# A change to a kernel

A Trainium2 kernel in raw Bass. Each change is traced through the code before it is run; then its result is given, and at the end why.

## The inputs

From the reference program:

~~~python
D_MODEL = 1024
BATCH = 1
SEQ = 1024
DEPTH = 1
MIX_WIDTH = D_MODEL
HEAD_DIM = 64
ATT_WIDTH = MIX_WIDTH // 2
ATT_HEADS = ATT_WIDTH // HEAD_DIM
IDX_HEADS = 4
IDX_DIM = HEAD_DIM
TOPK_MAX = 256
Q_BLOCK = 128
ROPE_THETA = 10000.0
INDEXER_SCALE = (IDX_HEADS ** -0.5) * (IDX_DIM ** -0.5)
SSD_WIDTH = MIX_WIDTH - ATT_WIDTH
SSD_HEAD_DIM = 64
SSD_HEADS = SSD_WIDTH // SSD_HEAD_DIM
SSD_GROUPS = 2
D_STATE = 64
CONV_WIDTH = 4
CONV_CH = SSD_WIDTH + 2 * SSD_GROUPS * D_STATE
CHUNK = 128
N_GROUPS_MOE = 4
EXPERTS_PER_GROUP = 4
N_EXPERTS = N_GROUPS_MOE * EXPERTS_PER_GROUP
TOP_K_IN_GROUP = 2
EXPERT_FF = 256
ALPHA = (2 * DEPTH) ** 0.25
BETA = (8 * DEPTH) ** -0.25
LN_EPS = 1e-5
IN_SPLIT_SIZES = (ATT_WIDTH, HEAD_DIM, HEAD_DIM, IDX_HEADS * IDX_DIM, IDX_DIM, IDX_HEADS, SSD_WIDTH, CONV_CH, SSD_HEADS)
IN_WIDTH = sum(IN_SPLIT_SIZES)
IN_SPLIT_POINTS = tuple(int(v) for v in np.cumsum(IN_SPLIT_SIZES)[:-1])
DEPTH_2 = 2
GRID_W = 64
NA_WIN_H = 8
NA_WIN_W = 16
def setup_inputs(seed=0):
    out = dict(first_inputs(seed))
    for name, value in second_inputs(seed + 1).items():
        if name != "x":
            out[name + "_2"] = value
    return out
def setup_inputs(seed=0):
    import zlib
    import numpy as np
    out = dict(_drawn_inputs(seed))
    spreads = {}
    factors = {'b_route_group': 5.802, 'b_route_expert': 5.144, 'swa_sink_2': 8.0, 'mla_q_norm_2': 2.681}
    for name, (base, spread) in spreads.items():
        noise = np.random.default_rng([zlib.crc32(name.encode()), seed]).standard_normal(out[name].shape)
        drawn = base * np.exp(spread * noise) if base else spread * noise
        out[name] = jnp.asarray(drawn.astype(out[name].dtype))
    for name, factor in factors.items():
        out[name] = (out[name] * factor).astype(out[name].dtype)
    return out
~~~

## The kernel

This version passes the check below. Parts that the changes do not touch are left out, as marked.

~~~python
from contextlib import ExitStack
import numpy as np
import concourse.bass as bass
from concourse import mybir
F32 = mybir.dt.float32
F32R = mybir.dt.float32r
U32 = mybir.dt.uint32
U16 = mybir.dt.uint16
I16 = mybir.dt.int16
BF16 = mybir.dt.bfloat16
ALU = mybir.AluOpType
ACT = mybir.ActivationFunctionType
AX = mybir.AxisListType
P = 128
S = 1024
D = 1024
T = S // P
# ... lines 18 to 21 left out
HD = 64
# ... lines 23 to 25 left out
SSD_HEADS = 8
# ... lines 27 to 51 left out
QUERY_CHUNKS = (0, 1, 4, 5, 6)
# ... lines 53 to 60 left out
        self.before = None
# ... lines 62 to 71 left out
class Stage:
    def __init__(self, book, *names, meanwhile=(), drain=True):
        self.book = book
        self.drain = drain
        self.names = names + (("moved",) if meanwhile else ())
        self.meanwhile = meanwhile
    def __enter__(self):
        book = self.book
        nc = book.nc
        book.count += 1
        self.own = ExitStack()
        self.sems = [self.own.enter_context(nc.semaphore(f"{n}_{book.count}")) for n in self.names]
        self.opened = ExitStack()
        block = self.opened.enter_context(nc.Block(no_gpsimd_drain=not self.drain))
        old = runs_of(book.before.sems) if book.before else []
        @block.sync
        def _(sp):
            for some in old:
                sp.sem_clear(some)
            for to, what in self.meanwhile:
                sp.dma_start(to, what).then_inc(self.sems[-1], 16)
        self.block = block
        return (block, *(self.sems[:-1] if self.meanwhile else self.sems))
    def __exit__(self, kind, value, trace):
        if kind is not None:
            return False
        if self.meanwhile:
            @self.block.sync
            def _(sp):
                sp.wait_ge(self.sems[-1], 16 * len(self.meanwhile))
        self.opened.close()
        if self.book.before:
            self.book.before.own.close()
        self.book.before = self
        return False
# ... lines 107 to 109 left out
    def step(self, ins):
        ins.then_inc(self.sem, 1)
        self.n += 1
        self.eng.wait_ge(self.sem, self.n)
def tile(t, size=P):
    return slice(t * size, (t + 1) * size)
def spread(ap, shape):
    return ap.unsqueeze(len(shape) - 1).broadcast_to(shape)
def turn(book, ps, ident, rows, turned, width, gain=None, meanwhile=()):
# ... lines 119 to 121 left out
    with Stage(book, "turned_full", "read_by_act", "read_by_dve", meanwhile=meanwhile) as (block, full, by_act, by_dve):
# ... lines 123 to 135 left out
        def _(act):
            for g, (c, h) in enumerate(groups):
                if g % 2 == 0:
# ... lines 139 to 142 left out
                    else:
                        nc.scalar.activation(out, ps[:, g % 8, :], ACT.Copy, scale=gain[:, c:c + 1]).then_inc(by_act, 1)
# ... lines 145 to 155 left out
def turn_split(book, ps, ident, rows, high, low, width, gain=None):
    nc = book.nc
    groups = [(c, h) for c in range(width // P) for h in range(2)]
    with Stage(book, "turned_full", "high_ready", "low_ready") as (block, full, high_ready, low_ready):
        @block.tensor
        def _(pe):
            for g, (c, h) in enumerate(groups):
                if g >= 8:
                    pe.wait_ge(low_ready, g - 7)
# ... lines 165 to 168 left out
        def _(act):
            for g, (c, h) in enumerate(groups):
# ... lines 171 to 174 left out
                else:
                    nc.scalar.activation(out, ps[:, g % 8, :], ACT.Copy, scale=gain[:, c:c + 1]).then_inc(high_ready, 1)
        @block.vector
        def _(dve):
            for g, (c, h) in enumerate(groups):
# ... lines 180 to 182 left out
                if gain is None:
                    nc.vector.tensor_tensor(out, ps[:, g % 8, :], top, ALU.subtract).then_inc(low_ready, 1)
                else:
                    nc.vector.scalar_tensor_tensor(out=out, in0=ps[:, g % 8, :], scalar=gain[:, c:c + 1], in1=top,
                                                   op0=ALU.mult, op1=ALU.subtract).then_inc(low_ready, 1)
# ... lines 188 to 195 left out
    for _ in range(turns):
# ... lines 197 to 199 left out
def attend_pairs(book, ps, ident, pairs, scale, widest, tables=None, gated=None):
# ... lines 201 to 218 left out
    with ExitStack() as ctx, Stage(
# ... lines 220 to 223 left out
        sb = lambda name, shape: ctx.enter_context(nc.sbuf_tensor(f"{name}{book.count}", shape, F32))
# ... lines 225 to 340 left out
        def _(dve):
            chain = Chain(dve, steps)
            def maxima(p):
# ... lines 344 to 365 left out
                else:
                    nc.vector.tensor_scalar(less[:, p % 4, :], m, -scale, None, ALU.mult).then_inc(logits_ready, 1)
# ... lines 368 to 375 left out
            def write(p):
# ... lines 377 to 382 left out
                nc.vector.tensor_tensor(pair["out"].rearrange("p (h d) -> p h d", d=HD),
                                        ps[:, 7, tile(p % 2)].rearrange("p (h d) -> p h d", d=HD),
                                        spread(over[:, p % 2, :], [P, 2, HD]), ALU.mult).then_inc(written, 1)
# ... lines 386 to 408 left out
def attend_latent(book, ps, ident, q, k, v, mix, scale, meanwhile):
    nc = book.nc
    H, PAIRS = MLA_HEADS, MLA_HEADS // 2
    N = T * H
    with ExitStack() as ctx, Stage(
# ... lines 414 to 417 left out
        sb = lambda name, shape: ctx.enter_context(nc.sbuf_tensor(f"{name}{book.count}", shape, F32))
# ... lines 419 to 426 left out
        def _(pe):
# ... lines 428 to 436 left out
            def values(p):
# ... lines 438 to 441 left out
                for c in range(T):
                    for i in range(2):
                        h = (2 * p + i) % H
                        last = nc.tensor.matmul(ps[i * HD:(i + 1) * HD, 6, tile(p % 2)], v[:, c, h * HD:(h + 1) * HD],
                                                turned[:, (2 * p + i) % 4, tile(c)], start=(c == 0),
                                                stop=(c == T - 1), skip_group_check=True)
# ... lines 448 to 474 left out
        def _(act):
            def exponentials(n):
# ... lines 477 to 483 left out
                nc.scalar.activation(probs[:, n % 2, :], source, ACT.Exp, scale=scale, bias=less[:, n % 4:n % 4 + 1],
# ... lines 485 to 503 left out
        def _(dve):
            chain = Chain(dve, steps)
            def maxima(n):
# ... lines 507 to 512 left out
                nc.vector.tensor_scalar(less[:, n % 4:n % 4 + 1], top[:, n % 2, 0:1], top[:, n % 2, 1:2], -scale, ALU.max,
                                        ALU.mult).then_inc(logits_ready, 1)
            def write(p):
# ... lines 516 to 521 left out
                nc.vector.tensor_tensor(mix[:, t, 256 + j * P:256 + (j + 1) * P].rearrange("p (h d) -> p h d", d=HD),
                                        ps[:, 7, tile(p % 2)].rearrange("p (h d) -> p h d", d=HD),
                                        spread(over[:, p % 2, :], [P, 2, HD]), ALU.mult).then_inc(written, 1)
# ... lines 525 to 536 left out
def project_index(book, ps, A, ident, xt, raw, small, turner, cos, sin):
# ... lines 538 to 540 left out
    with ExitStack() as ctx, Stage(book, *SLABS, "w_rows_in", "tables_in", "full", "kept", "small_full", "small_read",
                                   "turned_full", "first_cos", "cos_done", "sin_done", "rotated") as (block, *sems):
# ... lines 543 to 545 left out
        sb = lambda name, shape: ctx.enter_context(nc.sbuf_tensor(name, shape, F32))
# ... lines 547 to 622 left out
def choose_keys(book, ps, A, xt, raw, small, xbc, z, masks, moff, spare, turner, cos, sin, meanwhile):
# ... lines 624 to 642 left out
    with ExitStack() as ctx, Stage(book, "causal_in", "w_in0", "w_in1", "w_in2", "w_z_in", "edge_zero", "projected",
                                   "kept", "full", "positive", "scored", "dve_steps", "to_count", "act_steps", "high_found", "low_ready",
# ... lines 645 to 647 left out
            to_count, act_steps, high_found, low_ready, low_found, taps_in, summed, turned_full, cos_done, sin_done,
            rotated):
        w_in = [w_in0, w_in1, w_in2]
        sb = lambda name, shape: ctx.enter_context(nc.sbuf_tensor(name, shape, F32))
# ... lines 652 to 746 left out
        def _(act):
# ... lines 748 to 759 left out
            def search(keys, edges, wanted, bits):
                for b in range(bits - 1, -1, -1):
# ... lines 762 to 766 left out
                    for n in range(NA):
                        ins = nc.scalar.activation(edges[:, n:n + 1], taken[:, n:n + 1], ACT.Identity,
                                                   bias=edges[:, n:n + 1], scale=-(2.0 ** (b - 1)))
# ... lines 770 to 785 left out
            for n in range(NA):
                nc.scalar.activation(past[:, n:n + 1], edge_high[:, n:n + 1], ACT.Copy, bias=-0.5)
                ins = nc.scalar.activation(high[:, n:n + 1], edge_high[:, n:n + 1], ACT.Identity, scale=-1.0)
# ... lines 789 to 795 left out
            act.wait_ge(low_ready, 1)
# ... lines 797 to 807 left out
        def _(dve):
# ... lines 809 to 884 left out
            for b in range(30, -1, -1):
# ... lines 886 to 899 left out
                if b == 17:
# ... lines 901 to 905 left out
                    ins.then_inc(low_ready, 1)
# ... lines 907 to 930 left out
def state_space(book, ps, A, ident, ones, mixed, small, z, ssd, consts):
    nc = book.nc
    upto, bias, a_log, skip, hidden, places, root = consts
    H = SSD_HEADS
    TH = T * H
    G = H // 2
    with ExitStack() as ctx:
        sb = lambda name, shape: ctx.enter_context(nc.sbuf_tensor(name, shape, F32))
# ... lines 939 to 943 left out
        adt = sb("adt", [P, T, H])
        cum = sb("cum", [P, T, H])
        less_cum = sb("less_cum", [P, T, H])
        grown = sb("grown", [P, T, H])
        fade = sb("fade", [P, T, H])
        last_fade = sb("last_fade", [P, T, H])
        ss = sb("ss_ssd", [P, T])
# ... lines 951 to 987 stand in the diff
                act.wait_ge(exp_x, 1)
                nc.scalar.activation(u1[:, :, :], u1[:, :, :], ACT.Exp, scale=-1.0).then_inc(exp_a, 1)
                act.wait_ge(one_more, 1)
                nc.scalar.activation(u3[:, :, :], u2[:, :, :], ACT.Ln).then_inc(logged, 1)
                for g in range(T * 2):
                    t, part = divmod(g, 2)
                    act.wait_ge(full, g + 1)
                    w = HALF if part == 0 else P
                    nc.scalar.activation(xs[:, t, part * HALF:part * HALF + w], ps[:, g % 6, 0:w],
                                         ACT.Copy).then_inc(read, 1)
                act.wait_ge(cum_read, 1)
# ... lines 999 to 1004 stand in the diff
                over = bias[:, :].unsqueeze(1).broadcast_to([P, T, H])
                chain.step(nc.vector.tensor_tensor(dt[:, :, :], raw_dt, over, ALU.add))
                chain.step(nc.vector.tensor_scalar(u1[:, :, :], dt[:, :, :], -1.0, None, ALU.mult))
                nc.vector.tensor_tensor(u1[:, :, :], u1[:, :, :], dt[:, :, :], ALU.max).then_inc(exp_x, 1)
                dve.wait_ge(exp_a, 2)
                nc.vector.tensor_scalar(u2[:, :, :], u1[:, :, :], 1.0, None, ALU.add).then_inc(one_more, 1)
                dve.wait_ge(one_more, 1)
                dve.wait_ge(logged, 1)
# ... lines 1013 to 1016 left out
                chain.step(nc.vector.reciprocal(u2[:, :, :], u2[:, :, :]))
                chain.step(nc.vector.tensor_tensor(u3[:, :, :], u3[:, :, :], u2[:, :, :], ALU.mult))
                chain.step(nc.vector.tensor_tensor(u3[:, :, :], u3[:, :, :], u1[:, :, :], ALU.mult))
                chain.step(nc.vector.tensor_scalar(dt[:, :, :], dt[:, :, :], 0.0, None, ALU.max))
                chain.step(nc.vector.tensor_tensor(dt[:, :, :], dt[:, :, :], u3[:, :, :], ALU.add))
# ... lines 1022 to 1047 stand in the diff
            xdec = sb("xdec", [P, 2, H * HD])
            state = sb("state", [P, G * HD])
            state_new = sb("state_new", [P, G * HD])
            fade_pair = sb("fade_pair", [P, T, G])
            skipped = sb("skipped", [P, 2, H * HD])
            yo = sb("yo", [P, H * HD])
            junk = sb("junk2_ssd", [P, 2, HALF])
            @block.tensor
            def _(pe):
                def keep_warm(bank, products):
                    for _ in range(products):
# ... lines 1059 to 1066 stand in the diff
                        four = slice(4 * h, 4 * h + 4)
                        nc.tensor.matmul(ps[:, h, :], ident_r[:, :], hidden_r[:, :, :].rearrange("p a b -> p (a b)"),
                                         start=True, stop=False)
                        nc.tensor.matmul(ps[:, h, :], chunk_r[:, c, :],
                                         sums_high[:, four, :].rearrange("p a b -> p (a b)"), start=False, stop=False)
                        last = nc.tensor.matmul(ps[:, h, :], chunk_r[:, c, :],
                                                sums_low[:, four, :].rearrange("p a b -> p (a b)"),
                                                start=False, stop=True)
                    last.then_inc(spans_full, 1)
                def inside(c):
                    if c >= 1:
                        pe.wait_ge(pairs_ready, 2 * c)
                    for g in range(2):
                        half = slice(g * STATE, (g + 1) * STATE)
                        last = nc.tensor.matmul(ps[:, 2 + g, 0:P], mixed[half, 4, tile(c)], mixed[half, 5, tile(c)],
# ... lines 1082 to 1089 stand in the diff
                        inside(c + 1)
                    if c >= 1:
                        pe.wait_ge(state_ready, c)
                    keep_warm(6, 2)
                    pe.wait_ge(x_ready, c + 1)
                    for g in range(2):
# ... lines 1096 to 1106 left out
                    keep_warm(4, 4)
                    pe.wait_ge(pairs_ready, 2 * c + 2)
                    for h in range(H):
                        last = nc.tensor.matmul(ps[:, 4, h * HD:(h + 1) * HD], pairs[:, c % 2, h, :],
                                                xdt[:, c % 2, h * HD:(h + 1) * HD], start=True, stop=True,
                                                skip_group_check=True)
                    last.then_inc(inner_full, 1)
# ... lines 1114 to 1117 left out
            def _(act):
# ... lines 1119 to 1124 left out
                for c in range(T):
                    act.wait_ge(spans_full, c + 1)
                    if c >= 1:
                        act.wait_ge(pairs_ready, 2 * c)
# ... lines 1129 to 1131 left out
                    ins.then_inc(spans_ready, 1)
                    if c >= 2:
                        square(c - 2)
                square(T - 2)
                square(T - 1)
                act.wait_ge(means, 1)
                nc.scalar.activation(root[:, :], ss[:, :], ACT.Sqrt).then_inc(roots, 1)
            @block.gpsimd
# ... lines 1140 to 1147 stand in the diff
                        .then_inc(decayed, 1)
                pool.wait_ge(decayed, 2)
                for c in range(T):
                    if c >= 2:
                        pool.wait_ge(inner_full, c - 1)
                        pool.wait_ge(y_ready, c - 1)
                    nc.gpsimd.tensor_tensor(heads(xdt[:, c % 2, :]), heads(xs[:, c, 0:HALF]),
                                            spread(dt[:, c, :], [P, H, HD]), ALU.mult).then_inc(pool_steps, 1)
                    pool.wait_ge(pool_steps, c + 1)
                    nc.gpsimd.tensor_tensor(heads(xdec[:, c % 2, :]), heads(xdt[:, c % 2, :]),
                                            spread(fade[:, c, :], [P, H, HD]), ALU.mult).then_inc(x_ready, 1)
                    nc.gpsimd.tensor_tensor(heads(skipped[:, c % 2, :]), heads(xs[:, c, 0:HALF]),
                                            spread(skip[:, :], [P, H, HD]), ALU.mult).then_inc(skip_ready, 1)
            @block.vector
            def _(dve):
# ... lines 1163 to 1165 left out
                def pairs_of(c):
                    dve.wait_ge(spans_ready, c + 1)
                    dve.wait_ge(pairs_full, c + 1)
                    if c >= 2:
                        dve.wait_ge(inner_full, c - 1)
                    for g in range(2):
# ... lines 1172 to 1180 stand in the diff
                        pairs_of(c + 1)
                    dve.wait_ge(state_full, c + 1)
                    if c == 0:
                        dve.wait_ge(decayed, 2)
                        nc.vector.tensor_copy(state[:, :], ps[:, 6, 0:256]).then_inc(state_ready, 1)
                    else:
                        dve.wait_ge(outer_full, c)
                        chain.step(nc.vector.tensor_tensor(heads(state_new[:, :]), heads(state[:, :]),
                                                           spread(fade_pair[:, c, :], [P, G, HD]), ALU.mult))
# ... lines 1190 to 1192 left out
                    dve.wait_ge(inner_full, c + 1)
                    y = ssd[:, c, :]
                    if c >= 1:
                        for g in range(2):
                            part = slice(g * 256, (g + 1) * 256)
                            ins = nc.vector.tensor_tensor(heads(yo[:, part]), heads(ps[:, 5 + 2 * g, 0:256]),
                                                          spread(grown[:, c, g * G:(g + 1) * G], [P, G, HD]),
# ... lines 1200 to 1212 left out
def mix_out_square(book, ps, A, mine, ident, high, low, w, gain_row, gain, rows, stats, junk, logit):
    nc = book.nc
    units = [(h, slice(4 * q, 4 * q + 4)) for h in range(2) for q in range(2)]
    with ExitStack() as ctx, Stage(book, "w_in2", "w_in3", "rows_in0", "rows_in1", "rows_in2",
# ... lines 1217 to 1219 left out
                                   "low_ready", "gained", "full", "read", "squares", "means", "roots", "dve_steps",
                                   "normed", "turned_full", "turned_read", "parted", "parts_read", "routed", "blank", "kept0", "kept1", "kept2", "kept3",
# ... lines 1222 to 1224 left out
            route_in, high_ready, low_ready, gained, full, read, squares,
            means, roots, steps, normed, turned_full, turned_read, parted, parts_read, routed, blank,
# ... lines 1227 to 1242 left out
        def _(sp):
# ... lines 1244 to 1246 left out
            for u in range(2, 4):
                h, ks = units[u]
                sp.wait_ge(low_ready, u - 1)
# ... lines 1250 to 1253 left out
            sp.wait_ge(blank, 1)
            sp.dma_start(w_route[:, :, 0:EXPERTS], A["w_router"][mine]).then_inc(route_in, 16)
            sp.dma_start(folded[:, :], A["folded"]).then_inc(route_in, 16)
            for t in range(T):
                sp.wait_ge(read, T + t + 1)
# ... lines 1259 to 1266 left out
        def _(pe):
# ... lines 1268 to 1277 left out
            def route_tile(t):
# ... lines 1279 to 1281 left out
                for k in range(KD):
                    g = k % 3
                    last = nc.tensor.matmul(ps[32 * g:32 * g + 32, 3 + 2 * (t % 2), 0:P], w_route[:, k, :],
                                            turned[:, t % 2, k, :], start=(k < 3), stop=(k + 3 >= KD),
                                            skip_group_check=True)
# ... lines 1287 to 1302 left out
            for g in range(2 * T):
                h, t = divmod(g, T)
                pe.wait_ge(low_ready, 2 * h + 1)
                pe.wait_ge(split_low, 2 * t + 2 if h == 0 else 2 * T)
                if g >= 3:
                    pe.wait_ge(read, g - 2)
                cols = tile(h, HALF)
                split_products(nc, ps[:, g % 3, :],
                               [(high[:, k, tile(t)], low[:, k, tile(t)], w_high[:, k, cols], w_low[:, k, cols])
                                for k in range(KD)],
                               lambda: pe.wait_ge(low_ready, 2 * h + 2)).then_inc(full, 1)
# ... lines 1314 to 1331 left out
        def _(act):
            def group_square(t):
                for j, (a, b) in enumerate(SEGMENTS):
                    if t >= 2:
                        act.wait_ge(group_squares, 3 * (t - 2) + j + 1)
                    nc.scalar.activation(junk[:, t % 2, a:b], rows[:, t, a:b], ACT.Square, scale=(b - a) ** -0.5,
# ... lines 1338 to 1353 left out
            def square(t):
                act.wait_ge(read, T + t + 1)
# ... lines 1356 to 1409 left out
        def _(dve):
# ... lines 1411 to 1430 left out
            def split_of(t):
                for c in range(2):
                    dve.wait_ge(split_high, 2 * t + c + 1)
                    nc.vector.tensor_tensor(low[:, 4 * c:4 * c + 4, tile(t)],
                                            ps[:, 3 + 2 * (t % 2) + c, :].rearrange("p (a b) -> p a b", a=4),
                                            high[:, 4 * c:4 * c + 4, tile(t)].bitcast(F32),
                                            ALU.subtract).then_inc(split_low, 1)
            def weights_of(u):
                h, ks = units[u]
                dve.wait_ge(high_ready, u + 1)
                nc.vector.tensor_tensor(w_low[:, ks, tile(h, HALF)], w[:, u % 2, :, :],
                                        w_high[:, ks, tile(h, HALF)].bitcast(F32), ALU.subtract).then_inc(low_ready, 1)
# ... lines 1443 to 1449 left out
            nc.vector.memset(w_route[:, :, :], 0.0).then_inc(blank, 1)
            for g in range(2 * T):
                h, t = divmod(g, T)
                if g == T:
                    dve.wait_ge(route_in, 32)
                    nc.vector.tensor_tensor(w_route[:, :, 0:EXPERTS], w_route[:, :, 0:EXPERTS], spread(gain, [P, KD, EXPERTS]),
# ... lines 1456 to 1460 left out
                nc.vector.tensor_tensor(out, out, ps[:, g % 3, :], ALU.add).then_inc(read, 1)
# ... lines 1462 to 1472 left out
def mix_out_norm(book, ps, A, ident, high, low, rows, gain, shift, stats, logit):
# ... lines 1474 to 1476 left out
    with ExitStack() as ctx, Stage(book, "w_in0", "w_in1", "w_in2", "w_in3", "rows_in0", "rows_in1", "rows_in2",
                                   "rows_in3", "rows_in4", "rows_in5", "rows_in6", "rows_in7", "split_full",
                                   "split_high", "split_low", "consts_in", "high_ready",
                                   "low_ready", "full", "read", "moments", "roots", "dve_steps", "normed",
                                   "turned_full", "turned_read", "parted", "parts_read", "routed", "blank", "route_in",
                                   "stored") as (
            block, w_in0, w_in1, w_in2, w_in3, rows_in0, rows_in1, rows_in2, rows_in3, rows_in4, rows_in5, rows_in6,
            rows_in7, split_full, split_high, split_low, consts_in, high_ready, low_ready, full, read, moments, roots,
            steps, normed, turned_full, turned_read, parted, parts_read, routed, blank, route_in, stored):
# ... lines 1486 to 1494 left out
        bias = ctx.enter_context(nc.sbuf_tensor("b_route", [P, W], F32))
# ... lines 1496 to 1500 left out
        def _(sp):
# ... lines 1502 to 1507 left out
            for u in range(2, 4):
                h, ks = units[u]
                sp.wait_ge(low_ready, u - 1)
# ... lines 1511 to 1516 left out
            sp.wait_ge(blank, 1)
            sp.dma_start(w_route[:, :, 0:W], A["w_route"]).then_inc(route_in, 16)
            sp.dma_start(folded[:, :], A["folded"]).then_inc(route_in, 16)
            sp.dma_start(bias[:, :], A["b_route"].broadcast_to([P, W])).then_inc(route_in, 16)
# ... lines 1521 to 1525 left out
        def _(pe):
# ... lines 1527 to 1536 left out
            def route_tile(t):
# ... lines 1538 to 1540 left out
                for k in range(KD):
                    g = k % 3
                    last = nc.tensor.matmul(ps[32 * g:32 * g + 32, 3 + 2 * (t % 2), 0:P], w_route[:, k, :],
                                            turned[:, t % 2, k, :], start=(k < 3), stop=(k + 3 >= KD),
                                            skip_group_check=True)
# ... lines 1546 to 1560 left out
            for g in range(2 * T):
                h, t = divmod(g, T)
                pe.wait_ge(low_ready, 2 * h + 1)
                pe.wait_ge(split_low, 2 * t + 2 if h == 0 else 2 * T)
                if g >= 3:
                    pe.wait_ge(read, g - 2)
                cols = tile(h, HALF)
                split_products(nc, ps[:, g % 3, :],
                               [(high[:, k, tile(t)], low[:, k, tile(t)], w_high[:, k, cols], w_low[:, k, cols])
                                for k in range(KD)],
                               lambda: pe.wait_ge(low_ready, 2 * h + 2)).then_inc(full, 1)
# ... lines 1572 to 1636 left out
        def _(dve):
# ... lines 1638 to 1644 left out
            def norm(t):
# ... lines 1646 to 1648 left out
                chain.step(nc.vector.scalar_tensor_tensor(out=rows[:, t, :], in0=rows[:, t, :], scalar=mv[:, t, 0:1],
                                                          in1=gain[:, :], op0=ALU.subtract, op1=ALU.mult))
                nc.vector.scalar_tensor_tensor(out=rows[:, t, :], in0=rows[:, t, :], scalar=root[:, one],
                                               in1=shift[:, :], op0=ALU.mult, op1=ALU.add).then_inc(normed, 1)
            def split_of(t):
                for c in range(2):
                    dve.wait_ge(split_high, 2 * t + c + 1)
                    nc.vector.tensor_tensor(low[:, 4 * c:4 * c + 4, tile(t)],
                                            ps[:, 3 + 2 * (t % 2) + c, :].rearrange("p (a b) -> p a b", a=4),
                                            high[:, 4 * c:4 * c + 4, tile(t)].bitcast(F32),
                                            ALU.subtract).then_inc(split_low, 1)
            def weights_of(u):
                h, ks = units[u]
                dve.wait_ge(high_ready, u + 1)
                nc.vector.tensor_tensor(w_low[:, ks, tile(h, HALF)], w[:, u % 2, :, :],
                                        w_high[:, ks, tile(h, HALF)].bitcast(F32), ALU.subtract).then_inc(low_ready, 1)
# ... lines 1665 to 1668 left out
            nc.vector.memset(w_route[:, :, :], 0.0).then_inc(blank, 1)
            for g in range(2 * T):
# ... lines 1671 to 1677 left out
                nc.vector.scalar_tensor_tensor(out=out, in0=out, scalar=ALPHA, in1=ps[:, g % 3, :],
                                               op0=ALU.mult, op1=ALU.add).then_inc(read, 1)
# ... lines 1680 to 1683 left out
                if h == 1:
                    dve.wait_ge(read, g + 1)
# ... lines 1686 to 1693 left out
def route_one(book, A, logit, picked, weights, raw, meanwhile):
    nc = book.nc
    GR, PER = 4, 4
    with ExitStack() as ctx, Stage(book, "shifted", "exps", "dve_steps", "falling_ready", meanwhile=meanwhile) as (
            block, shifted, exps, steps, falling_ready):
        sb = lambda name, shape: ctx.enter_context(nc.sbuf_tensor(name, shape, F32))
# ... lines 1700 to 1708 left out
        both = sb("both", [P, T, PER])
        inner = sb("inner", [P, T, PER])
# ... lines 1711 to 1727 left out
        def _(dve):
# ... lines 1729 to 1738 left out
            nc.vector.tensor_tensor(b[:, :, :], groups, spread(m[:, :], [P, T, GR]), ALU.subtract).then_inc(shifted, 1)
# ... lines 1740 to 1755 left out
            nc.vector.tensor_tensor(second_w, m2[:, :], m[:, :], ALU.subtract).then_inc(shifted, 1)
# ... lines 1757 to 1766 left out
def place_tokens(book, ps, A, picked, ones, consts, slots, block_tokens, block_expert, block_slot, expert_ends):
# ... lines 1768 to 1771 left out
    with ExitStack() as ctx, Stage(book, "rows_ready", "counted_ready", "sums_full", "onehots_ready", "tokens_full",
                                   "dve_steps") as (block, rows_ready, counted_ready, sums_full, onehots_ready,
                                                    tokens_full, steps):
        sb = lambda name, shape: ctx.enter_context(nc.sbuf_tensor(name, shape, F32))
        both = sb("both_picked", [P, E, T])
# ... lines 1777 to 1787 left out
        at = sb("at", [P, 2 * T])
# ... lines 1789 to 1817 left out
        def _(dve):
# ... lines 1819 to 1855 left out
            for n in range(4):
                some = slice(n * QUARTER, (n + 1) * QUARTER)
                tt(hot_slot[:, some, :], count[:, :].unsqueeze(1).broadcast_to([P, QUARTER, P]),
                   spread(within[:, some], [P, QUARTER, P]), ALU.is_equal).then_inc(onehots_ready, 1)
# ... lines 1860 to 1874 left out
def experts_one(book, ps, A, ident, block_tokens, block_expert, block_slot, expert_ends, raw):
# ... lines 1876 to 1878 left out
    with ExitStack() as ctx:
        sb = lambda name, shape, dt=F32: ctx.enter_context(nc.sbuf_tensor(name, shape, dt))
# ... lines 1881 to 1893 left out
        with Stage(book, "raw_ready", "x_turned", "x_high_ready", "x_low_ready", "up_high_ready", "up_low_ready",
# ... lines 1895 to 1947 left out
                def step(b, half):
                    if there(b + 3):
                        gather(b + 3, 1 - half)
# ... lines 1951 to 2000 left out
                def step(b, half):
                    if there(b + 1):
                        up(b + 1, 1 - half, (0, 1))
                    turn_hid(b)
                    if there(b + 1):
                        up(b + 1, 1 - half, (2, 3))
                    if there(b + 2):
                        turn_rows(b + 2, half)
                    down(b, half)
# ... lines 2010 to 2054 left out
                def step(b, half):
                    s, more = b + 2, there(b + 2)
                    if more:
                        slot = begin(s)
                        high_up(s, slot, 0)
                    if not isinstance(b, int) or b >= 1:
                        store(b - 1, 1 - half)
                    high_hid(b)
                    if more:
                        high_up(s, slot, 1)
                        high_up(s, slot, 2)
                    if there(b + 1):
                        gate(b + 1, 1 - half)
                    if more:
                        high_x(s, half)
                        high_up(s, slot, 3)
                    keep(b, half)
                    if more:
                        high_down(s, slot, half)
# ... lines 2074 to 2083 left out
            def _(dve):
                def low_x(s, half):
                    for h in range(2):
                        dve.wait_ge(x_high_ready, 2 * s + h + 1)
                        four = slice(4 * h, 4 * h + 4)
                        nc.vector.tensor_tensor(x_low[:, half, four, :].rearrange("p a b -> p (a b)"), ps[:, 2 + h, :],
                                                x_high[:, half, four, :].rearrange("p a b -> p (a b)").bitcast(F32),
                                                ALU.subtract).then_inc(x_low_ready, 1)
                def low_up(s, slot, n):
                    dve.wait_ge(up_high_ready, 4 * s + n + 1)
                    nc.vector.tensor_tensor(up_low[:, n:n + 1, :], up_raw(slot, n), up_high[:, n:n + 1, :].bitcast(F32),
                                            ALU.subtract).then_inc(up_low_ready, 1)
                def low_down(s, slot, half):
                    dve.wait_ge(down_high_ready, s + 1)
                    nc.vector.tensor_tensor(down_part(down_low, half), down_raw(slot),
                                            down_part(down_high, half).bitcast(F32),
                                            ALU.subtract).then_inc(down_low_ready, 1)
# ... lines 2101 to 2105 left out
                def low_hid(b):
                    dve.wait_ge(h_high_ready, b + 1)
                    nc.vector.tensor_tensor(h_low[:, :], ps[:, 4, 0:2 * P], h_high[:, :].bitcast(F32),
                                            ALU.subtract).then_inc(h_low_ready, 1)
                def step(b, half):
                    s, more = b + 2, there(b + 2)
                    if more:
                        slot = slot_of(dve, s)
                        low_up(s, slot, 0)
                    low_hid(b)
                    if more:
                        low_up(s, slot, 1)
                        low_x(s, half)
                    if there(b + 1):
                        hidden(b + 1, 1 - half)
                    if more:
                        low_up(s, slot, 2)
                        low_up(s, slot, 3)
                        low_down(s, slot, half)
# ... lines 2125 to 2133 left out
def combine_norm(book, ps, A, ident, slots, weights, rows, gain, shift, stats, after):
    nc = book.nc
    PLACES, BANKS, BY_DVE = 8, 4, (3, 6, 7)
    with ExitStack() as ctx, Stage(book, "diagonal_ready", "mixed_full", "summed", "gain_in", "shift_in", "moments",
# ... lines 2138 to 2177 left out
        def _(act):
# ... lines 2179 to 2183 left out
            for n in range(2 * T):
                nc.scalar.activation(diagonal[:, n, :], ident[:, :], ACT.Copy,
                                     scale=weights[:, n % 2, n // 2:n // 2 + 1]).then_inc(diagonal_ready, 1)
# ... lines 2187 to 2207 left out
        def _(dve):
# ... lines 2209 to 2212 left out
            def norm(t):
# ... lines 2214 to 2216 left out
                nc.vector.scalar_tensor_tensor(out=rows[:, t, :], in0=rows[:, t, :], scalar=mv[:, t, 0:1],
                                               in1=gain[:, :], op0=ALU.subtract, op1=ALU.mult).then_inc(gained, 1)
# ... lines 2219 to 2238 left out
def project_two(book, ps, A, layer, ident, high, low, qk, places, rows_out, scratch, band, sink, stats, summed, meanwhile):
# ... lines 2240 to 2261 left out
    with ExitStack() as ctx, Stage(book, "rows_in0", "rows_in1", "rows_in2", "rows_in3", "rows_in4", "rows_in5",
# ... lines 2263 to 2280 left out
        def _(sp):
# ... lines 2282 to 2290 left out
            def load_rows(t):
                sp.dma_start(places[:, t % PLACES, :], A["residual_rows"][:, t, :]).then_inc(rows_in[t], 16)
# ... lines 2293 to 2297 left out
            def load_gain():
                sp.dma_start(gain_row[:, :],
                             A["attn_rows"][bass.ds(layer, 1)].broadcast_to([P, D])).then_inc(gain_in, 16)
# ... lines 2301 to 2317 left out
            for j in range(2, len(loads)):
                sp.wait_ge(low_ready, j - 1)
# ... lines 2320 to 2322 left out
        def _(pe):
            def turn_chunk(r):
                m = rotated_chunks[r]
                pe.wait_ge(tables_in, 16 * TABLES)
                for h in range(2):
                    if r >= 1:
                        pe.wait_ge(sin_done, 2 * (r - 1) + h + 1)
                    pe.wait_ge(read, group_of[m, h] + 1)
# ... lines 2331 to 2375 left out
        def _(act):
# ... lines 2377 to 2399 left out
            def keep(g):
# ... lines 2401 to 2407 left out
                else:
                    nc.scalar.activation(qk[m][:, tile(part, HALF)], ps[:, bank_of[g], :], ACT.Copy,
                                         scale=HD ** -0.5 if m in QUERY_CHUNKS else 1.0).then_inc(read, 1)
# ... lines 2411 to 2502 left out
def latent_heads(book, ps, A, layer, ident, lat, rope_rows, k_rope, q, k, q_parts, k_parts, v, stats):
    nc = book.nc
    H = MLA_HEADS
# ... lines 2506 to 2522 left out
    with ExitStack() as ctx, Stage(book, "gain_in", "w_in", "tables_in", "squares", "means", "roots", "dve_steps",
# ... lines 2524 to 2527 left out
        sb = lambda name, shape: ctx.enter_context(nc.sbuf_tensor(f"{name}{book.count}", shape, F32))
# ... lines 2529 to 2602 left out
        def _(act):
# ... lines 2604 to 2613 left out
            def take(g):
# ... lines 2615 to 2618 left out
                if kind == "turn":
                    nc.scalar.activation(latents[:, i, half], ps[:, bank, :], ACT.Copy,
                                         scale=gain[:, i:i + 1]).then_inc(read, 1)
# ... lines 2622 to 2668 left out
        def _(dve):
            chain = Chain(dve, steps)
            def scale(s):
# ... lines 2672 to 2725 left out
        sb = lambda name, shape, dt=F32: ctx.enter_context(nc.sbuf_tensor(f"{name}{book.count}", shape, dt))
# ... lines 2727 to 2795 left out
def experts_two(book, ps, A, layer, taken_in, summed, kept, ident, gain, gates, index, raw, rows_dram, sum_dram):
    nc = book.nc
    UP, RING, AHEAD = UP_UNITS, 6, 4
    with ExitStack() as ctx:
        sb = lambda name, shape, dt=F32: ctx.enter_context(nc.sbuf_tensor(f"{name}{book.count}", shape, dt))
# ... lines 2801 to 2814 left out
        with Stage(book, *unit_sems, "high_ready", "low_ready", "unit_used", "x_turned", "x_high_ready",
# ... lines 2816 to 2914 left out
            def _(act):
# ... lines 2916 to 2921 left out
                def high_x(e):
                    for h in range(2):
                        act.wait_ge(x_turned, 2 * e + h + 1)
                        for j in range(4):
                            c = 4 * h + j
                            ins = nc.scalar.activation(x_high[:, c, :], ps[:, h, tile(j)], ACT.Copy,
                                                       scale=gain[:, c:c + 1])
# ... lines 2929 to 3052 left out
        at = (lo - t + 1) * P
# ... lines 3054 to 3060 left out
def block_one(book, ps, A, ident, ones, stats):
    nc = book.nc
    moff = [P * t * (t + 1) // 2 for t in range(T)]
    sb = lambda ctx, name, shape: ctx.enter_context(nc.sbuf_tensor(name, shape, F32))
    with ExitStack() as mid:
        heads_out = sb(mid, "heads_out", [P, T, D])
        ssd = heads_out[:, :, HALF:D]
        with ExitStack() as choice:
# ... lines 3069 to 3073 left out
            with ExitStack() as early:
# ... lines 3075 to 3078 left out
                upto = sb(early, "upto", [P, P])
# ... lines 3080 to 3083 left out
                places = sb(early, "places", [P, SSD_HEADS + T])
# ... lines 3085 to 3137 left out
    sb = lambda ctx, name, shape, dt=F32: ctx.enter_context(nc.sbuf_tensor(f"{name}{book.count}", shape, dt))
# ... lines 3139 to 3208 left out
def finish_two(book, A, summed, stats, sb):
    nc = book.nc
    ss, root = stats[:, 0, 0:T], stats[:, 1, 0:T]
    with ExitStack() as ctx:
# ... lines 3213 to 3217 left out
        with Stage(book, *row_sems, "gain_in", "squares", "means", "roots", "inverses", "scaled", "stored") as (
# ... lines 3219 to 3246 left out
            def _(dve):
                def scale(t):
# ... lines 3249 to 3263 left out
def program(nc, A):
    with ExitStack() as ctx:
        ps = ctx.enter_context(nc.psum_tensor("ps", [P, 8, BANK], F32))
        ident = ctx.enter_context(nc.sbuf_tensor("ident", [P, P], F32))
        ones = ctx.enter_context(nc.sbuf_tensor("ones", [P, P], F32))
        stats = ctx.enter_context(nc.sbuf_tensor("stats", [P, 2, 3 * T], F32))
        book = Book(nc)
# ... lines 3271 to 3418 left out
~~~

## The check

Each version is built for the chip and then run in the instruction-level simulator with its race detector on. The run must end, and the outputs must be finite and agree with the reference within bounds. A version can fail by a data race, a semaphore race, a deadlock, NaN or inf, wrong values, a read of memory that it has not written, or a refusal by the build. The simulator fills memory that was never written with NaN and refuses most reads of bytes that still belong to an earlier tile.

## Change 1, to the kernel above

~~~diff
--- before.py
+++ after.py
@@ -951,37 +951,43 @@
         rounded = lambda name, shape: ctx.enter_context(nc.sbuf_tensor(name, shape, F32R))
         ident_r = rounded("ident_r", [P, P])
         hidden_r = rounded("hidden_r", [P, 4, P])
-        chunk_r = rounded("chunk_r", [TH, T, P])
-        cum_high = rounded("cum_high", [TH, P])
-        cum_low = sb("cum_low", [TH, P])
-        with Stage(book, "full", "read", "exp_a", "exp_x", "one_more", "logged", "adt_ready", "cum_full", "turned_full",
-                   "cum_read", "fades", "dve_steps") as (
-                block, full, read, exp_a, exp_x, one_more, logged, adt_ready, cum_full, turned_full, cum_read,
+        chunk_r = rounded("chunk_r", [P, T, P])
+        cum_high = rounded("cum_high", [P, P])
+        cum_low = sb("cum_low", [P, P])
+        sums_high = rounded("sums_high", [P, H, P])
+        sums_low = rounded("sums_low", [P, H, P])
+        with Stage(book, "full", "read", "exp_a", "exp_x", "one_more", "logged", "adt_ready", "cum_full", "blank",
+                   "low_ready", "cum_read", "fades", "dve_steps") as (
+                block, full, read, exp_a, exp_x, one_more, logged, adt_ready, cum_full, blank, low_ready, cum_read,
                 fades, steps):
             raw_dt = small[:, :, DT0:DT0 + H]
             @block.tensor
             def _(pe):
+                steps_of = adt[:, :, :].rearrange("p t h -> p (t h)")
                 for g in range(T * 2):
                     t, part = divmod(g, 2)
+                    if g == 12:
+                        pe.wait_ge(adt_ready, 1)
+                        nc.tensor.matmul(ps[:, 6, 0:TH], upto[:, :], steps_of, start=True, stop=True)
+                        nc.tensor.matmul(ps[:, 7, 0:TH], ones[:, :], steps_of, start=True, stop=True)
+                        nc.tensor.matmul(ps[0:TH, 6, P:2 * P], steps_of, upto[:, :], start=True, stop=True,
+                                         skip_group_check=True).then_inc(cum_full, 1)
                     if g >= 6:
                         pe.wait_ge(read, g - 5)
                     for j in range(4 if part == 0 else 1):
                         c = 4 * part + j
                         last = nc.tensor.transpose(ps[:, g % 6, tile(j)], mixed[:, c, tile(t)], ident[:, :])
                     last.then_inc(full, 1)
-                pe.wait_ge(adt_ready, 1)
-                nc.tensor.matmul(ps[:, 6, 0:T * H], upto[:, :], adt[:, :, :].rearrange("p t h -> p (t h)"),
-                                 start=True, stop=True).then_inc(cum_full, 1)
-                nc.tensor.matmul(ps[:, 7, 0:T * H], ones[:, :], adt[:, :, :].rearrange("p t h -> p (t h)"),
-                                 start=True, stop=True).then_inc(cum_full, 1)
                 pe.wait_ge(read, 12)
-                nc.tensor.matmul(ps[0:TH, 5, 0:P], adt[:, :, :].rearrange("p t h -> p (t h)"), upto[:, :],
-                                 start=True, stop=True, skip_group_check=True).then_inc(turned_full, 1)
+                for _ in range(10):
+                    nc.tensor.matmul(ps[:, 5, 0:P], ident[:, :], ident[:, :], start=True, stop=True)
             @block.gpsimd
             def _(pool):
                 nc.gpsimd.tensor_copy(ident_r[:, :], ident[:, :])
                 nc.gpsimd.tensor_copy(hidden_r[:, :, :], hidden[:, :].unsqueeze(1).broadcast_to([P, 4, P]))
-                nc.gpsimd.tensor_copy(chunk_r[:, :, :], spread(places[0:TH, H:H + T], [TH, T, P]))
+                nc.gpsimd.tensor_copy(chunk_r[:, :, :], spread(places[:, H:H + T], [P, T, P]))
+                nc.gpsimd.memset(cum_high[TH:P, :].bitcast(F32), 0.0).then_inc(blank, 1)
+                nc.gpsimd.memset(cum_low[TH:P, :], 0.0).then_inc(blank, 1)
             @block.scalar
             def _(act):
                 nc.scalar.activation(a_log[:, :], a_log[:, :], ACT.Exp).then_inc(exp_a, 1)
@@ -999,6 +1005,10 @@
                 nc.scalar.activation(grown[:, :, :], cum[:, :, :], ACT.Exp).then_inc(fades, 1)
                 nc.scalar.activation(fade[:, :, :], u1[:, :, :], ACT.Exp).then_inc(fades, 1)
                 nc.scalar.activation(last_fade[:, :, :], u2[:, :, :], ACT.Exp).then_inc(fades, 1)
+                act.wait_ge(blank, 2)
+                act.wait_ge(low_ready, 1)
+                for h in range(H):
+                    nc.scalar.activation(sums_low[:, h, :], cum_low[:, :], ACT.Copy, scale=places[:, h:h + 1])
             @block.vector
             def _(dve):
                 chain = Chain(dve, steps)
@@ -1022,26 +1032,27 @@
                 rate = a_log[:, :].unsqueeze(1).broadcast_to([P, T, H])
                 chain.step(nc.vector.tensor_tensor(adt[:, :, :], dt[:, :, :], rate, ALU.mult))
                 nc.vector.tensor_scalar(adt[:, :, :], adt[:, :, :], -1.0, None, ALU.mult).then_inc(adt_ready, 1)
-                dve.wait_ge(cum_full, 2)
+                dve.wait_ge(cum_full, 1)
                 cums = ps[:, 6, 0:T * H].rearrange("p (t h) -> p t h", t=T)
                 lasts = ps[:, 7, 0:T * H].rearrange("p (t h) -> p t h", t=T)
                 chain.step(nc.vector.tensor_copy(cum[:, :, :], cums))
                 chain.step(nc.vector.tensor_scalar(less_cum[:, :, :], cum[:, :, :], -1.0, None, ALU.mult))
                 chain.step(nc.vector.tensor_copy(u2[:, :, :], lasts))
                 nc.vector.tensor_tensor(u1[:, :, :], u2[:, :, :], cum[:, :, :], ALU.subtract).then_inc(cum_read, 1)
-                dve.wait_ge(turned_full, 1)
-                chain.step(nc.vector.tensor_copy(cum_high[:, :], ps[0:TH, 5, 0:P]))
-                nc.vector.tensor_tensor(cum_low[:, :], ps[0:TH, 5, 0:P], cum_high[:, :].bitcast(F32),
-                                        ALU.subtract)
-        with Stage(book, "sums_ready", "spans_full", "spans_ready", "pairs_full", "pairs_ready", "x_ready",
+                chain.step(nc.vector.tensor_copy(cum_high[0:TH, :], ps[0:TH, 6, P:2 * P]))
+                nc.vector.tensor_tensor(cum_low[0:TH, :], ps[0:TH, 6, P:2 * P], cum_high[0:TH, :].bitcast(F32),
+                                        ALU.subtract).then_inc(low_ready, 1)
+                dve.wait_ge(blank, 1)
+                nc.vector.tensor_tensor(sums_high[:, :, :],
+                                        cum_high[:, :].bitcast(F32).unsqueeze(1).broadcast_to([P, H, P]),
+                                        spread(places[:, 0:H], [P, H, P]), ALU.mult)
+        with Stage(book, "spans_full", "spans_ready", "pairs_full", "pairs_ready", "x_ready",
                    "inner_full", "outer_full", "state_full", "state_ready", "decayed", "skip_ready", "y_ready",
                    "gated", "squares", "means", "roots", "pool_steps", "dve_steps") as (
-                block, sums_ready, spans_full, spans_ready, pairs_full, pairs_ready, x_ready, inner_full,
+                block, spans_full, spans_ready, pairs_full, pairs_ready, x_ready, inner_full,
                 outer_full, state_full, state_ready, decayed, skip_ready, y_ready, gated, squares, means, roots,
                 pool_steps, steps), ExitStack() as inner:
             sb = lambda name, shape: inner.enter_context(nc.sbuf_tensor(name, shape, F32))
-            sums_high = inner.enter_context(nc.sbuf_tensor("sums_high", [TH, H, P], F32R))
-            sums_low = inner.enter_context(nc.sbuf_tensor("sums_low", [TH, H, P], F32R))
             spans = sb("spans", [P, H, P])
             pairs = sb("pairs", [P, 2, H, P])
             xdt = sb("xdt", [P, 2, H * HD])
@@ -1059,8 +1070,6 @@
                         nc.tensor.matmul(ps[:, bank, :], ident_r[:, :],
                                          hidden_r[:, :, :].rearrange("p a b -> p (a b)"), start=True, stop=True)
                 def span(c):
-                    if c == 0:
-                        pe.wait_ge(sums_ready, 2)
                     if c >= 1:
                         pe.wait_ge(spans_ready, c)
                     for h in range(2):
@@ -1082,8 +1091,8 @@
                                                 start=True, stop=True)
                     last.then_inc(pairs_full, 1)
                 inside(0)
-                keep_warm(0, 12)
                 span(0)
+                keep_warm(4, 10)
                 span(1)
                 for c in range(T):
                     if c + 1 < T:
@@ -1140,8 +1149,6 @@
             def _(pool):
                 def heads(ap):
                     return ap.rearrange("p (h d) -> p h d", d=HD)
-                nc.gpsimd.tensor_tensor(sums_low[:, :, :], cum_low[:, :].unsqueeze(1).broadcast_to([TH, H, P]),
-                                        spread(places[0:TH, 0:H], [TH, H, P]), ALU.mult).then_inc(sums_ready, 1)
                 for g in range(2):
                     half = slice(g * STATE, (g + 1) * STATE)
                     nc.gpsimd.tensor_copy(fade_pair[half, :, :], last_fade[half, :, g * G:(g + 1) * G])\
@@ -1172,9 +1179,6 @@
                         nc.vector.tensor_tensor(pairs[:, c % 2, 4 * g:4 * g + 4, :], spans[:, 4 * g:4 * g + 4, :],
                                                 ps[:, 2 + g, 0:P].unsqueeze(1).broadcast_to([P, 4, P]),
                                                 ALU.mult).then_inc(pairs_ready, 1)
-                nc.vector.tensor_tensor(sums_high[:, :, :],
-                                        cum_high[:, :].bitcast(F32).unsqueeze(1).broadcast_to([TH, H, P]),
-                                        spread(places[0:TH, 0:H], [TH, H, P]), ALU.mult).then_inc(sums_ready, 1)
                 pairs_of(0)
                 for c in range(T):
                     if c + 1 < T:
~~~

### Trace

1. The hunks, in order.
- Hunk 1: `chunk_r`, `cum_high`, `cum_low` grow from TH = 64 to 128 partitions. `sums_high` and `sums_low` move to the outer scope as F32R [128, 8, 128]. Semaphore `turned_full` goes; `blank` and `low_ready` come. The three cumulative matmuls move into the transpose loop at g == 12, the third now into `ps[0:64, 6, 128:256]`, with a single `cum_full` increment. Ten warm-up matmuls go into bank 5. GpSimd zeroes partitions 64..127 of `cum_high` and `cum_low`.
- Hunk 2: ScalarE writes `sums_low[:, h, :]` after `blank >= 2` and `low_ready >= 1`.
- Hunk 3: VectorE waits `cum_full >= 1`, reads bank 6 columns 128..255, increments `low_ready`, and writes `sums_high` after `blank >= 1`. Stage 2 loses `sums_ready` and the two allocations.
- Hunk 4: the `sums_ready` wait in `span(0)` goes.
- Hunk 5: `keep_warm(0, 12)` before `span(0)` becomes `keep_warm(4, 10)` after it.
- Hunks 6 and 7: the old producers of `sums_low` and `sums_high` leave stage 2.

2. Does the move to g == 12 form a wait cycle? TensorE waits `adt_ready >= 1` after twelve `full` increments. `adt_ready` needs `logged` and `exp_a >= 2`. ScalarE issues Exp, Exp and Ln before its copy loop, so `logged` does not depend on `full`. After `cum_full`, TensorE goes on to g = 12..15 with waits `read >= 7, 8, 9, 10`, which ScalarE meets from its loop. ScalarE's `cum_read` wait comes after all sixteen copies and needs only `cum_full`. `blank` comes from GpSimd with no wait in front. No cycle exists.

3. Banks 6 and 7. Matmul 1 writes bank 6 columns 0..63 on 128 partitions, matmul 2 bank 7 columns 0..63, matmul 3 bank 6 columns 128..255 on partitions 0..63. The Trainium skill, PSUM — Partial Sum Buffer, states that a starting matmul clears the written-bits of the bank and leaves the data, and that matmuls start and complete in program order. Matmul 1's values therefore survive matmul 3, nothing accumulates onto them, and the one increment on matmul 3 covers all three. All contract over 128 rows, so no second row tile is involved. VectorE reads both banks after `dve.wait_ge(cum_full, 1)`. The transposes use banks g % 6 = 0..5 only, and ScalarE reads those banks only. In this stage VectorE is alone on banks 6 and 7 after that wait.

4. The ten warm-up matmuls write `ps[:, 5, 0:128]`. Bank 5 is used by g = 5 and g = 11; g = 12..15 use banks 0, 1, 2, 3. ScalarE's read of bank 5 at g = 11 is increment number 12 of `read`. Can the warm-up meet that read? `pe.wait_ge(read, 12)` stands in front of it. VectorE no longer reads bank 5. The copies for g = 12..15 lie in banks 0..3. That wait closes it.

5. `cum_low`, read by ScalarE over 128 partitions. Partitions 0..63 come from the VectorE subtract, which increments `low_ready`. Partitions 64..127 come from the second memset. `act.wait_ge(blank, 2)` needs both memsets, and `act.wait_ge(low_ready, 1)` the subtract. Every byte is written and ordered. The memsets and the VectorE writes cover disjoint partitions.

6. `cum_high`, read by VectorE over 128 partitions. Partitions 0..63 come from the copy under `chain.step`, which waits on its own increment. Partitions 64..127 come from the first memset, behind `dve.wait_ge(blank, 1)`. Could the second memset supply that 1 instead? Both increments come from GpSimd, first `cum_high`, then `cum_low`. The Trainium skill, GPSIMD Engine Reference, states that an instruction completes only when all eight cores have finished and that each core starts the next instruction after finishing its share of the earlier one. The second completion thus implies that every core has finished its share of the first. The value 1 belongs to the `cum_high` memset, and no other engine increments `blank`.

7. `places[:, ...]` is now read on partitions 64..127, which the passing version never read. The tensor is [128, 16]. The line that fills it is left out. If it is filled on all partitions with finite values, rows 64..127 of `sums_high` and `sums_low` are 0 times a finite number, so 0. The span matmul contracts `chunk_r[:, c, :]` with those rows, so the extra 64 rows add nothing whatever finite values `chunk_r` holds. Rows 0..63 equal the old values: `cum_low * places[:, h]` as an activation scale, `cum_high * places` as before. The allocation on P partitions fits a full fill, but the printed lines do not settle it.

8. Operand legality. `cum_high` is F32R and feeds `sums_high` only through `.bitcast(F32)`; it is never a matmul operand, so a memset through an F32 view of it rounds nothing that TensorE reads. The memsets start at partition 64, a quadrant boundary, in SBUF. `ACT.Copy` with a [128, 1] pointer scale already appears in `latent_heads` and `combine_norm`. Its F32R destination resembles the `x_high` write in `experts_two`, whose dtype line is left out; on this destination the Trainium skill does not say. The VectorE product has two SBUF inputs, both starting at partition 0. The subtract has one PSUM input.

9. The removed `sums_ready` waits. The writers of `sums_high` and `sums_low` now carry no increment and end stage 1. `ident_r`, `hidden_r`, `chunk_r` and the old `cum_low` subtract were ordered the same way, through `self.opened.close()` on a `Block` with `drain=True`. The new writers sit on ScalarE and VectorE inside that same block, and `span(0)` sits in the next block. The order rests on the block close.

10. Stage 2 warm-up. `keep_warm(4, 10)` writes the whole of bank 4 between `span(0)` (banks 0, 1) and `span(1)`. Who reads bank 4 then? VectorE reads it only after `dve.wait_ge(inner_full, c + 1)`, and the first `inner_full` increment comes from a later matmul. ScalarE reads banks 0 and 1, VectorE banks 2 and 3 in `pairs_of(0)`. The later matmuls into bank 4 use `start=True` and overwrite. `span(1)` keeps `pe.wait_ge(spans_ready, 1)`. The removed `keep_warm(0, 12)` carried no wait, and `span(0)` opens each bank with `start=True`.

11. Neighbours of the removed producers. On GpSimd the `fade_pair` copies read `last_fade` from stage 1. On VectorE `pairs_of(0)` begins with its own waits. Neither depended on the removed lines.

12. Space. `sums_high` and `sums_low` take 8 × 128 × 4 = 4096 bytes per partition each, before and after. Stage 2's total is unchanged, since fewer partitions still reserve the bytes everywhere. Stage 1 grows by 8 KiB and stays under stage 2.

13. Weighing. No fault is certain. The possible ones are an unfilled upper half of `places` (step 7), a refusal of the F32R handling (step 8), and the `blank >= 1` wait (step 6). The riskiest new access on the printed lines is the full-height read of `cum_high` and `cum_low`, closed by `dve.wait_ge(blank, 1)`, `act.wait_ge(blank, 2)` and `act.wait_ge(low_ready, 1)`. The forecast is a pass.

Verdict before the run: it passes the check (chance of passing: 70 in 100).

### Result

The version failed with a data race.

~~~text
RaceCondition: Serialization hazard (Pool instruction with Q7 core 4 writing SBUF partitions 64-79 then Pool instruction with Q7 core 0 writing SBUF partitions 64-79): the earlier instruction is Pool instruction #16 and engine Pool is only synchronized with Pool instructions through #13 when the current instruction issues; two Q7 cores both reading, or both writing, the same 16 SBUF partitions at the same time can corrupt data and hang the Pool engine (seen on trn2 hardware). Make the Pool engine wait for the earlier instruction's completion before it issues the current one.
Earlier instruction:
I-1848 :  PL TensorCopy out=[dt.float32r@chunk_r_set:[[1024, 128], [1, 1024]]] in=[dt.float32@places_set+8:[[16, 128], [1, 8], [0, 128]]] 
Current instruction:
I-1849 :  PL Memset out=[dt.float32@cum_high_set+8192:[[128, 64], [1, 128]]] mode=Const constant=0  update:S[blank_4]++1
~~~

## Trying a fix

The message pairs two Pool instructions: #16, the `chunk_r` copy, and the `cum_high` memset (offset 8192 = 64 × 128). Q7 cores count from the operand's start partition. The change grew `chunk_r` to 128 partitions, so core 4 writes 64-79; the memset starts at 64, so core 0 writes 64-79. Nothing waits between them (synchronized only through #13), so core 0 may start while core 4 still writes. Different tensors do not help. Pool must wait for the copy's completion; `blank` can count it first, making three increments. Both memsets share one core mapping and need no wait between them. ScalarE's count becomes 3. VectorE also waits for 3, because counting a subset would leave the second memset's increment ordered by neither the wait nor the first completion.

~~~diff
--- before.py
+++ after.py
@@ -986,5 +986,6 @@
                 nc.gpsimd.tensor_copy(ident_r[:, :], ident[:, :])
                 nc.gpsimd.tensor_copy(hidden_r[:, :, :], hidden[:, :].unsqueeze(1).broadcast_to([P, 4, P]))
-                nc.gpsimd.tensor_copy(chunk_r[:, :, :], spread(places[:, H:H + T], [P, T, P]))
+                nc.gpsimd.tensor_copy(chunk_r[:, :, :], spread(places[:, H:H + T], [P, T, P])).then_inc(blank, 1)
+                pool.wait_ge(blank, 1)
                 nc.gpsimd.memset(cum_high[TH:P, :].bitcast(F32), 0.0).then_inc(blank, 1)
                 nc.gpsimd.memset(cum_low[TH:P, :], 0.0).then_inc(blank, 1)
@@ -1006,5 +1007,5 @@
                 nc.scalar.activation(fade[:, :, :], u1[:, :, :], ACT.Exp).then_inc(fades, 1)
                 nc.scalar.activation(last_fade[:, :, :], u2[:, :, :], ACT.Exp).then_inc(fades, 1)
-                act.wait_ge(blank, 2)
+                act.wait_ge(blank, 3)
                 act.wait_ge(low_ready, 1)
                 for h in range(H):
@@ -1043,5 +1044,5 @@
                 nc.vector.tensor_tensor(cum_low[0:TH, :], ps[0:TH, 6, P:2 * P], cum_high[0:TH, :].bitcast(F32),
                                         ALU.subtract).then_inc(low_ready, 1)
-                dve.wait_ge(blank, 1)
+                dve.wait_ge(blank, 3)
                 nc.vector.tensor_tensor(sums_high[:, :, :],
                                         cum_high[:, :].bitcast(F32).unsqueeze(1).broadcast_to([P, H, P]),
~~~

Pool issues the memsets only after the copy has completed, so no two cores write partitions 64-79 together. The later increments of `blank` follow Pool's own wait, and the other two waits count all three, so no semaphore race or deadlock arises. No memory is added. What remains is what the first fault may have hidden: the upper half of `places`, and the F32R destination on ScalarE. A pass is likelier than not. Chance of passing: 77 in 100.

The patched version passed the check.

The pass confirms the wait on Pool and, with it, the full-height `places` read and the F32R destination; the version was not run on a chip. The line that fills `places` is left out, so the run alone speaks for that read. The patch cures the fault and gives up the overlap of the copies with the memsets. "ordered by neither" is not borne out: as step 6 argues, each core takes its share of the second memset after its share of the first, so the second completes after the first. No run tried a VectorE wait for 2. No other printed place needs mending.

## Why change 1 failed

The rule comes from the message: two Q7 cores may not both write, or both read, the same 16 partitions at once. The Trainium skill, GPSIMD Engine Reference, agrees that consecutive Pool instructions are no barrier between cores.

In the passing kernel the three copies of this block also have no waits, but all start at partition 0, so each partition keeps one core.

The message reports corruption and hangs on trn2.

The trace in hindsight. No step compared the new memsets with their neighbour on GpSimd, the `chunk_r` copy. Step 8 closed them with "The memsets start at partition 64, a quadrant boundary, in SBUF", which tests legality only. Step 6 cited the GpSimd page for the order of the `blank` increments and repeated that each core starts the next instruction after its own share, but did not ask what one core running ahead of another means for the copy and the memset. Step 13 called the full-height read of `cum_high` and `cum_low` the riskiest new access, while the fault lay in the memset's write, and none of its listed possible faults was this one.

The printed block showed the sign: full-height copies from partition 0, then a write from `TH`, with no `pool.wait_ge`. The passing kernel has `pool.wait_ge(decayed, 2)` between its half-height `fade_pair` copies and the full-height products, likely in part for the same reason.

The counts in steps 2 and 4 hold. The patched version keeps the full-height `places` read (step 7) and the F32R handling (step 8). It replaces `blank >= 1` on VectorE (step 6) by a wait for 3; whether a wait that leaves out the second memset fails was not run.

To carry over. When a change adds, moves or widens a GpSimd compute instruction, look for an earlier one with a different start partition where both write, or both read, some of the same partitions through different cores. Check that GpSimd waits for the earlier one's completion before it issues the later one, even where the tensors differ.
